# A change to a kernel

A Trainium2 kernel in Tile. Each change is traced through the code before it is run; then its result is given, and at the end why.

## The inputs

From the reference program:

~~~python
D_MODEL = 1024
BATCH = 1
SEQ = 512
DEPTH = 2
D_RNN = 1024
RNN_BLOCKS = 16
RNN_BLOCK = D_RNN // RNN_BLOCKS
CONV_WIDTH = 4
LRU_C = 8.0
N_HEADS = 16
QK_NOPE = 64
QK_ROPE = 32
V_HEAD = 64
Q_LORA = 384
KV_LORA = 256
ROPE_THETA = 10000.0
Q_BLOCK = 128
D_MIX = N_HEADS * V_HEAD
IN_WIDTH = 2 * D_RNN + Q_LORA + KV_LORA + QK_ROPE + 2 * D_MIX
D_FF = 3 * D_MODEL
FFN_CONV_WIDTH = 3
ALPHA = (2 * DEPTH) ** 0.25
BETA = (8 * DEPTH) ** -0.25
EPS = 1e-6
NEG_INF = -1e30
HY_WIDTH = D_MODEL // 4
HY_GROUPS = 4
ATT_WIDTH = D_MODEL // 2
ATT_HEADS = 4
ATT_HEAD_DIM = ATT_WIDTH // (2 * ATT_HEADS)
POOL_WINDOWS = (2, 4, 8, 16)
POOL_WIDTH = D_MODEL - HY_WIDTH - ATT_WIDTH
POOL_GROUP = POOL_WIDTH // len(POOL_WINDOWS)
IN_WIDTH_2 = 3 * HY_WIDTH + 3 * ATT_WIDTH + POOL_WIDTH
ROPE_THETA_2 = 500000.0
ROPE_DIM = ATT_HEAD_DIM // 4
HY_EMB = 33
HY_BANDS = (HY_EMB - 1) // 2
HY_FILTER_HIDDEN = 64
HY_DECAY_TARGET = 1e-2
HY_FAST_DECAY = 0.3
HY_SLOW_DECAY = 1.5
HY_SHIFT = 0.0
def setup_inputs(seed=0):
    out = dict(first_inputs(seed))
    for name, value in second_inputs(seed + 1).items():
        if name != "x":
            out[name + "_2"] = value
    return out
def setup_inputs(seed=0):
    import zlib
    import numpy as np
    out = dict(_drawn_inputs(seed))
    spreads = {}
    factors = {'gx_b': 8.0,
     'ga_b': 27.099,
     'q_norm_g': 8.0,
     'kv_norm_g': 8.0,
     'ffn_conv_b': 3.672,
     'hy_conv_b_2': 3.948,
     'hy_fb1_2': 6.194,
     'hy_freq1_2': 5.392,
     'hy_fb2_2': 4.656,
     'hy_freq2_2': 5.101,
     'att_lq1_2': 7.924,
     'att_lk1_2': 5.522,
     'att_lk2_2': 11.13,
     'att_subln_g_2': 3.466,
     'pool_b_2': 7.706,
     'pool_scale_2': 4.454,
     'moe_bgc_2': 7.952,
     'moe_bgf_2': 25.298,
     'ple_bg_2': 26.165,
     'att_lq2_2': 4.401}
    for name, (base, spread) in spreads.items():
        noise = np.random.default_rng([zlib.crc32(name.encode()), seed]).standard_normal(out[name].shape)
        drawn = base * np.exp(spread * noise) if base else spread * noise
        out[name] = jnp.asarray(drawn.astype(out[name].dtype))
    for name, factor in factors.items():
        out[name] = (out[name] * factor).astype(out[name].dtype)
    return out
~~~

## The kernel

This version passes the check below. Parts that the changes do not touch are left out, as marked.

~~~python
import math
from contextlib import ExitStack
from itertools import chain
import numpy as np
import concourse.bass as bass
import concourse.tile as tile
from concourse import mybir
F32 = mybir.dt.float32
F32R = mybir.dt.float32r
BF16 = mybir.dt.bfloat16
I32 = mybir.dt.int32
AF = mybir.ActivationFunctionType
OP = mybir.AluOpType
AX = mybir.AxisListType
DEPTH = 2
S = 512
D = 1024
P = 128
NT = S // P
# ... lines 20 to 25 left out
        self.parts, self.at, self.n = [], {}, 0
    def add(self, key, a):
        a = np.ascontiguousarray(a)
        self.at[key] = (self.n, a.shape[1])
# ... lines 30 to 32 left out
        return np.ascontiguousarray(np.concatenate(self.parts, axis=1))
def fold(v):
    return np.asarray(v).reshape(-1, P).T
def mtile(w, cols):
    a = w[:, cols]
    k, m = a.shape
    return a.reshape(k // P, P, m).transpose(1, 0, 2).reshape(P, -1)
def lay_out(i):
    A = {}
# ... lines 42 to 46 left out
    win, gates, uq, uk, uv, wup = [], [], [], [], [], []
# ... lines 48 to 51 left out
    for l in range(DEPTH):
# ... lines 53 to 56 left out
        t += [mtile(w, o_kr + np.tile(pe, 4))]
        for m in range(8):
            t += [mtile(w, o + P * m + r) for o in (o_x, o_g, o_a, o_b)]
        win.append(np.stack(t))
        gt = np.zeros((8, P, 2 * P), np.float32)
# ... lines 62 to 65 left out
        gates.append(gt)
        w = g["w_uq"][l]
        t = []
        for m in range(8):
            a, b = 2 * m * 96, (2 * m + 1) * 96
            ev = mtile(w, a + np.concatenate([nope, 64 + pe, 64 + sw]))
            od = mtile(w, b + np.concatenate([64 + pe, 64 + sw, nope]))
            t.append(np.concatenate([ev, od], axis=1))
        uq.append(np.stack(t))
        w = g["w_ukv"][l]
        t = []
        for m in range(8):
            t.append(mtile(w, np.concatenate([2 * m * P + nope, (2 * m + 1) * P + nope])))
        uk.append(np.stack(t).reshape(2, 4, P, 256).transpose(0, 2, 1, 3).reshape(2, P, 1024))
        vc = np.concatenate([h * P + 64 + nope for h in range(16)])
        uv.append(w[:, vc].reshape(2, P, 1024))
        w = g["w_up"][l]
        t = []
        for m in range(24):
            t += [mtile(w, P * m + r), mtile(w, 3072 + P * m + r)]
        wup.append(np.stack(t))
    A["w_in"], A["w_gate"], A["w_uq"], A["w_uk"], A["w_uv"] = map(np.stack, (win, gates, uq, uk, uv))
    A["w_out"] = g["w_out"].reshape(DEPTH, 8, P, D)
    A["w_up"] = np.stack(wup)
    A["w_down"] = g["w_down"].reshape(DEPTH, 24, P, D)
    A["ln"] = np.stack([np.stack([g[n][l] for n in ("ln1_g", "ln1_b", "ln2_g", "ln2_b")])
                        for l in range(DEPTH)]).reshape(DEPTH * 4, 1, D)
    V = Cols()
# ... lines 94 to 109 left out
    lay_out2(g, A, V)
    A["vec"] = V.array()
    A["ident"] = np.eye(P, dtype=np.float32)
    A["mask"] = np.where(rr[:, None] >= rr[None, :], 0.0, NEG).astype(np.float32)
    return A, V.at
# ... lines 115 to 121 stand in the diff
        for h in range(4):
            t += [mtile(w, 1280 + P * h + r), mtile(w, 768 + P * h + r)]
# ... lines 124 to 140 stand in the diff
    pw = np.zeros((DEPTH, P, 2, P), f4)
    for l in range(DEPTH):
        for j in range(4):
            t, o = divmod(j, 2)
            pw[l, 64 * o:64 * o + 64, t, 64 * o:64 * o + 64] = g["pool_w_2"][l, j]
# ... lines 146 to 154 stand in the diff
    f2 = np.zeros((P, P), f4)
    f3 = np.zeros((DEPTH, P, 512), f4)
    for l in range(DEPTH):
        c = slice(64 * l, 64 * l + 64)
        f1[:33, c] = g["hy_fw1_2"][l]
        f2[c, c] = g["hy_fw2_2"][l]
        f3[l, c] = g["hy_fw3_2"][l]
    A["fw1"], A["fw2"], A["fw3"] = f1, f2, f3
    for n in ("hy_fb1_2", "hy_freq1_2", "hy_fb2_2", "hy_freq2_2"):
        V.add(n, g[n].reshape(P, 1))
    for l in range(DEPTH):
# ... lines 166 to 170 left out
        V.add(("pb", l), fold(g["pool_b_2"][l].reshape(-1)))
        V.add(("psc", l), fold(g["pool_scale_2"][l]))
    t = np.linspace(0.0, 1.0, S, dtype=f4)[:, None]
    wpos = (f4(2.0 * math.pi) * np.arange(S, dtype=f4)[:, None] / f4(S)).astype(f4)
    bands = np.linspace(1e-4, 15, 16, dtype=f4)[None, :]
    z = np.concatenate([t, np.cos(wpos * bands), -np.sin(wpos * bands)], axis=-1).astype(f4)
    zT = np.zeros((P, S), f4)
    zT[:33] = z.T
    A["zT"] = zT
    de = np.linspace(math.log(1e-2) / 1.5, math.log(1e-2) / 0.3, 256, dtype=f4)[None, :]
    wd = np.exp(-t * np.abs(de)).astype(f4)
    wb = wd.copy()
    wb[0] = 0.0
    A["wind"] = np.concatenate([wd, wb], axis=1).reshape(4, P, 512)
# ... lines 185 to 189 left out
    a = np.stack([C, Sn]).reshape(2, 4, P, 4, P)
    A["dft"] = a.transpose(3, 2, 1, 0, 4).reshape(4, P, 1024).astype(f4)
    cf = np.full(S, 2.0 / 1024)
    cf[0] = 1.0 / 1024
    IC, IS = np.cos(ph).T * cf[:, None], np.sin(ph).T * cf[:, None]
    IS[0] = alt / 1024
    A["idft"] = np.concatenate([IC, IS], axis=1).reshape(4, P, 1024).astype(f4)
    Z = np.zeros((4, P, P), f4)
    Z[:, :, 0] = alt.reshape(4, P)
    A["alt"] = Z.transpose(1, 0, 2).reshape(P, 512)
    inv = np.power(f4(500000.0), -np.arange(0, 16, 2, dtype=f4) / f4(16)).astype(f4)
    ang = np.arange(S, dtype=f4)[:, None] * inv[None, :]
    C2, S2 = np.ones((P, S), f4), np.zeros((P, S), f4)
    for o in (0, 64):
        C2[o:o + 16] = np.tile(np.cos(ang).T, (2, 1))
        S2[o:o + 8] = -np.sin(ang).T
        S2[o + 8:o + 16] = np.sin(ang).T
    A["C2"], A["S2"] = C2, S2
    pos = np.arange(S)
    rc = np.ones((2, P, S), f4)
    for j, w in enumerate((2, 4, 8, 16)):
        lo, hi = np.clip(pos - w // 2, 0, S - 1), np.clip(pos + w // 2 - 1, 0, S - 1)
        rc[j // 2, 64 * (j % 2):64 * (j % 2) + 64] = (f4(1.0) / (hi - lo + 1).astype(f4))[None, :]
    A["rcnt"] = rc
    A["upper"] = (r[:, None] < r[None, :]).astype(f4)
    io = np.zeros((P, 32 + P), f4)
    for q in range(8):
        io[:, 2 * q:2 * q + 2] = np.stack([r + 1, 0 * r + P * (q % 4)], 1)
    io[:, 16:16 + P] = np.arange(P)
    io[:, 16 + P:] = np.where(np.arange(16) < NS, 2.0 * S, P)
    A["iota"] = io
NE = 18
NS = 3
SLOT = list(range(15)) + [14, 15, 15]
XH = 5
AHEAD = 5
# ... lines 226 to 231 stand in the diff
WORK = "cwtpsbf"
MIX_LO = "q2", "q3", "k2", "k3", "p0", "p1", "x00", "x01"
MIX_SEQ = "k1 q1 a0 k2 b0 q2 a1 k3 b1 q3 a2 p0 b2 a3 p1 b3 x0 x1".split()
MIX_ORDER = (2, 3, 4, 6, 7, 0, 1, 5)
class Stream:
    def __init__(self, k, tag, width, raw, bufs, ahead, pool):
        self.pool = pool
        self.k, self.tag, self.width = k, tag, width
        self.nraw, self.bufs, self.ahead = raw, bufs, ahead
        self.items, self.index = [], {}
# ... lines 242 to 248 left out
        self.raw, self.parts, self.live = {}, {}, 0
        self.lo_engine = lambda n: "gpsimd" if self.items[n][0][0] in ("uq", "uk") else "vector"
    def plan(self, key, ap):
        self.index[key] = len(self.items)
        self.items.append((key, ap))
    def load(self, upto):
        nc = self.k.nc
        while self.dma_at < min(upto, self.end()):
# ... lines 257 to 259 left out
            if self.loads[0] < self.nraw or not self.more():
                kind = 0
                raw = self.pool.tile([P, self.width], F32, name=f"raw{self.tag}", tag=f"raw{self.tag}", bufs=self.nraw)
                raw = [raw[:, :n]]
            elif self.extra is not None and self.loads[1] < XRAW:
                kind = 1
                raw = [self.extra.tile([P, self.width], F32, name="rawx", tag="rawx", bufs=XRAW)[:, :n]]
# ... lines 267 to 283 left out
    def split(self):
# ... lines 285 to 287 left out
        hi = self.pool.tile([P, self.width], F32R, name=f"hi{self.tag}", tag=f"hi{self.tag}", bufs=self.bufs)
# ... lines 289 to 307 left out
    def pump(self, at):
        if self.stop is not None:
            at = min(at, self.stop)
        while self.split_at < min(at, self.end()) and self.live < self.bufs:
            self.split()
    def get(self, key):
        n = self.index[key]
        self.pump(n + 1 + self.ahead)
        if n not in self.parts:
            raise RuntimeError(f"no buffer for {key}")
        return self.parts[n]
    def done(self, key):
        del self.parts[self.index[key]]
        self.live -= 1
def run_all(gen):
    for _ in gen:
        pass
class Kern:
    def __init__(self, ctx, tc, a, at, out):
        self.ctx, self.tc, self.nc, self.a, self.at, self.out = ctx, tc, tc.nc, a, at, out
        self.const = ctx.enter_context(tc.tile_pool(name="const", bufs=1))
        self.wpool = ctx.enter_context(tc.tile_pool(name="wp", bufs=1))
        self.ps = ctx.enter_context(tc.tile_pool(name="ps", bufs=8, space=bass.MemoryType.PSUM))
        self.dram = ctx.enter_context(tc.tile_pool(name="dram", bufs=1, space=bass.MemoryType.DRAM))
        ctx.enter_context(tc.manual_schedule())
        self.bpool = ctx.enter_context(tc.tile_pool(name="bp", bufs=1))
        self.W = Stream(self, "w", 1024, 3, 6, 2, self.wpool)
    def k2(self, dt=F32, name="k2"):
        return self.pool.tile([P, 512], dt, name=name, tag="k2", bufs=self.nk2)
    def b16(self, dt, shape, name="b16"):
        return self.bpool.tile([P] + shape, dt, name=name, tag="b16", bufs=3)
    def bank(self, name="bank"):
        return self.ps.tile([P, 512], F32, name=name, tag="bank", bufs=8)
# ... lines 341 to 349 left out
    def mm3(self, out, lhs, rhs, start, stop):
        mm = self.nc.tensor.matmul
        mm(out, lhsT=lhs[0], rhs=rhs[0], start=start, stop=False)
        mm(out, lhsT=lhs[0], rhs=rhs[1], start=False, stop=False)
        mm(out, lhsT=lhs[1], rhs=rhs[0], start=False, stop=stop)
# ... lines 355 to 380 left out
    def plan(self):
        a, W = self.a, self.W
        for l in range(DEPTH):
            names = ["kv0", "kv1", "q0", "q1", "q2", "kr"] + [f"{c}{m}" for m in range(8) for c in "xgab"]
            for j, n in enumerate(names):
                W.plan(("in", l, n), a["w_in"][l, j])
                if l == 0 and n in ("g1", "g2", "g3", "g4"):
                    q = int(n[1]) - 1
                    W.plan(("dft0", q), a["dft"][q])
            for j in range(2):
                W.plan(("uv", l, j), a["w_uv"][l, j])
            for m in range(8):
                if m % 4 == 0:
                    W.plan(("uk", l, m // 4), a["w_uk"][l, m // 4])
                W.plan(("uq", l, m), a["w_uq"][l, m])
            for j in range(8):
                W.plan(("out", l, j), a["w_out"][l, j])
            for half in range(2):
                for j in range(12):
                    for c in range(2):
                        W.plan(("up", l, 12 * half + j, c), a["w_up"][l, 2 * (12 * half + j) + c])
                for j in range(12):
                    W.plan(("down", l, 12 * half + j), a["w_down"][l, 12 * half + j])
    def constants(self):
# ... lines 405 to 407 left out
        self.ident = c.tile([P, P], F32, name="ident")
# ... lines 409 to 456 left out
        nc.gpsimd.dma_start(pos, bass.AP(tensor=p.tensor, offset=p.offset, ap=[[0, P], [1, S]]))
# ... lines 458 to 484 left out
        g = pool.tile([P, D], F32, name="lng", tag="lng", bufs=2)
# ... lines 486 to 505 left out
    def ln_post(self, t, xt, x):
        nc = self.nc
        for q in range(2):
            pt = self.bank("tp")
            for j in range(4):
                nc.tensor.transpose(pt[:, P * j:P * j + P], x[:, P * (4 * q + j):P * (4 * q + j) + P], self.ident)
            dst = [y[:, 4 * q:4 * q + 4, P * t:P * t + P] for y in xt]
            src = pt.rearrange("p (a b) -> p a b", a=4)
            nc.scalar.copy(dst[0], src)
            nc.vector.tensor_tensor(dst[1], src, dst[0].bitcast(F32), op=OP.subtract)
    def gemm_a(self, out, w, xt, nk=8, m0=0, stride=P, cols=slice(0, S)):
        for k in range(nk):
            o = m0 + k * stride
            self.mm3(out[:, cols], [y[:, o:o + P] for y in w], [y[:, k, cols] for y in xt], k == 0, k == nk - 1)
# ... lines 520 to 536 left out
    def gemm_b_ln(self, keys, lhs, banks, first, resid, x, xt, gb, eps, tail=4, after=lambda t: None, late=()):
# ... lines 538 to 563 left out
    def block1_layer(self, l, xt, x_src):
        nc, W, G = self.nc, self.W, self.G
# ... lines 566 to 638 left out
        def lru(m):
# ... lines 640 to 650 left out
            gb = tile_of(f"g{m}")
# ... lines 652 to 692 left out
        wv = [W.get(("uv", l, j)) for j in range(2)]
# ... lines 694 to 714 left out
        fp = self.tc.tile_pool(name="ffn", bufs=1)
        self.fctx = ExitStack()
        fp = self.fctx.enter_context(fp)
        gb = self.ln_load(4 * l, fp)
# ... lines 719 to 722 left out
        xt = [self.b16(F32R, [8, S], f"xt{s_}") for s_ in range(2)]
# ... lines 724 to 727 left out
        def between(h, j):
            if h == 0 and j == 1:
                self.ln_post(2, xt, x[2])
            if h == 0 and j == 3:
                self.ln_post(3, xt, x[3])
# ... lines 733 to 760 left out
        with self.fctx:
# ... lines 762 to 770 left out
            gb = self.ln_load(4 * l + 2, fp)
            if l + 1 == DEPTH:
                gb = gb + self.ln_load2(0, fp, 2)
# ... lines 774 to 781 left out
    def attention(self, l, ap, kvT, qT, kt, vt, ysum, thb, nope_rows):
        nc, W = self.nc, self.W
# ... lines 784 to 787 left out
        pt = [ap.tile([P, 1408], F32R, name=n) for n in ("pth", "ptl")]
# ... lines 789 to 859 left out
        def trans(h):
            p, _ = Pm.pop(h)
# ... lines 862 to 896 left out
        def merge(m):
            zz = z.pop(m)
            hi, lo = self.k2(F32R, "mgh"), self.k2(F32R, "mgl")
            nc.scalar.activation(hi, zz, AF.Copy, scale=0.5)
# ... lines 901 to 905 left out
        for h in range(NH + 2):
            kb = None
            for c in ORDER:
# ... lines 909 to 915 left out
                elif c == "A" and h < NH:
# ... lines 917 to 931 left out
                elif c == "T" and 1 <= h <= NH:
# ... lines 933 to 936 left out
    def plan2(self):
        a, W = self.a, self.W
        for l in range(DEPTH):
            def tiles(*names):
                order = ["v0", "v1", "x10", "x11", "k0", "q0", "k1", "q1", "k2", "q2", "k3", "q3", "x00", "x01", "p0", "p1"]
                for n in names:
                    W.plan(("in2", l, n), a["w_in2"][l, order.index(n)])
            tiles("v0", "v1", "x10", "x11", "k0", "q0")
            for j in range(4):
                W.plan(("wv2", l, j), a["w_v2"][l, j])
            for name in MIX_SEQ:
                c, j = name[0], int(name[1])
                if c in "ab":
                    n = {"a": "dft", "b": "idft"}[c]
                    W.plan((n, l, j), a[n][j])
                else:
# ... lines 953 to 963 stand in the diff
            for e in range(NE + 1):
                if e in LOOP_PLE:
                    ple(LOOP_PLE[e])
                for n, b, m in (("e13", e, 4), ("e2", e - 1, 2)):
                    if 0 <= b < NE and (n, SLOT[b]) not in seen:
                        seen.add((n, SLOT[b]))
                        for j in range(m):
                            W.plan((n, l, m * SLOT[b] + j), a["w_" + n][l, m * b + j] if b < NS else None)
            ple(3)
# ... lines 973 to 991 left out
    def filters(self, fp):
# ... lines 993 to 1004 left out
        for n, (w, fb, fr) in enumerate(((f1, "hy_fb1_2", "hy_freq1_2"), (f2, "hy_fb2_2", "hy_freq2_2"))):
# ... lines 1006 to 1052 left out
        for n in range(4):
            w = self.W.get(("dft0", n))
            bc = self.bank("kc")
            for t in range(4):
                o = 2 * t * P
                self.mm3(bc, [y[:, o:o + P] for y in w], [y[:, t] for y in hp], t == 0, t == 3)
# ... lines 1059 to 1064 left out
            kt = [self.k2(name="kt") for _ in range(DEPTH)]
            for l in range(DEPTH):
                c = slice(256 * l, 256 * l + 256)
                nc.scalar.copy(kt[l][:, 0:256], bc[:, c])
# ... lines 1069 to 1078 left out
            for t in range(4):
                o = (2 * t + 1) * P
                self.mm3(bs, [y[:, o:o + P] for y in w], [y[t] for y in hm], t == 0, t == 3)
            self.W.done(("dft0", n))
            for l in range(DEPTH):
                c = slice(256 * l, 256 * l + 256)
                nc.scalar.copy(kt[l][:, 256:512], bs[:, c])
# ... lines 1086 to 1090 left out
            if n == 0:
# ... lines 1092 to 1099 left out
                nc.gpsimd.tensor_tensor(self.hsc, self.hsc, self.eps[:, 2:3].to_broadcast([P, 4]), op=OP.pow)
# ... lines 1101 to 1104 left out
    def constants2(self):
# ... lines 1106 to 1109 left out
        q.dma_start(self.S2, a["S2"])
        lm = self.k2(name="lm")
        ap = a["lam"]
        q.dma_start(lm, bass.AP(tensor=ap.tensor, offset=ap.offset, ap=[[0, P], [1, 512]]))
        self.iota = c.tile([P, a["iota"].shape[1]], F32, name="iota")
# ... lines 1115 to 1123 stand in the diff
        self.lam = c.tile([P, 8], F32, name="lamc")
        self.sg = c.tile([P, DEPTH], F32, name="sgc")
        def rest():
            nc.vector.tensor_copy(self.upper, up[:, :P])
            nc.vector.memset(self.onesb, 1.0)
            nc.scalar.copy(self.onesr, self.ones)
            v = lm.rearrange("p (l s n d) -> p l s n d", l=2, s=2, n=2)
            pr = self.k2(name="lmp")
            pv = pr[:, :256].rearrange("p (l n d) -> p l n d", l=2, n=2)
            nc.vector.tensor_tensor(pv, v[:, :, 0], v[:, :, 1], op=OP.mult)
            lam = self.lam
            nc.vector.tensor_reduce(lam[:, 0:4], pr[:, :256].rearrange("p (a d) -> p a d", a=4), axis=AX.X, op=OP.add)
# ... lines 1136 to 1142 left out
    def row_load(self, r, t):
        a = self.a["rows2"]
        self.nc.sync.dma_start(t, bass.AP(tensor=a.tensor, offset=a.offset + r * D, ap=[[0, P], [1, D]]))
    def ln_load2(self, row, pool, nb=1):
        g = pool.tile([P, D], F32, name="lng", tag="lng", bufs=2)
        b = pool.tile([P, D], F32, name="lnb", tag="lnb", bufs=nb)
        self.row_load(row, g)
        self.row_load(row + 1, b)
        return g, b
    def block2_mixer(self, l, xt, banks4):
        nc, W = self.nc, self.W
        pre = dict(zip(["v0", "v1", "x10", "x11"], banks4))
        mix = [None] * 8
        def tile_of(n):
            if n in pre:
                return pre.pop(n)
            w = W.get(("in2", l, n))
            b = self.bank("in2")
            self.gemm_a(b, w, xt)
            W.done(("in2", l, n))
            return b
        def conv3(b, j, name):
            y = self.k2(name=name)
            nc.scalar.activation(y, b, AF.Identity, bias=self.v(("hb", l), j), scale=self.v(("hw", l, 1), j))
# ... lines 1167 to 1170 left out
        for j in range(2):
# ... lines 1172 to 1174 left out
            vx.append(y)
# ... lines 1176 to 1186 left out
        half = [slice(0, 64), slice(64, 128)]
# ... lines 1188 to 1225 left out
        wv = [W.get(("wv2", l, j)) for j in range(4)]
# ... lines 1227 to 1360 left out
        def pv(h):
# ... lines 1362 to 1365 left out
            nc.scalar.copy(o, b)
# ... lines 1367 to 1369 left out
            nc.gpsimd.tensor_tensor(e, e, self.eps[:, 1:2].to_broadcast([P, 4]), op=OP.mult)
# ... lines 1371 to 1374 left out
        def norm_end(h):
# ... lines 1376 to 1378 left out
            mix[MIX_ORDER.index(2 + h)] = (self.k2(F32R, "mxh"), self.k2(F32R, "mxl"))
            self.split(*mix[MIX_ORDER.index(2 + h)], o)
        front, back = {}, {}
        def at(n, key, f, arg, g=None):
            front[n] = key, f, arg
            if g is not None:
                back.setdefault(n + 1, []).append((g, arg))
                if g is pool_sums:
                    back.setdefault(n + 3, []).append((pool_mid, arg))
        kinds = {"k": (ktile, kback), "q": (qtile, qback), "a": (fta, ftback), "b": (ftb, None), "p": (pool_tile, pool_sums),
                 "x": (hy_end, None)}
        for n, name in enumerate(MIX_SEQ):
            c, j = name[0], int(name[1])
            key = {"a": ("dft", l, j), "b": ("idft", l, j), "x": ("in2", l, f"x0{j}")}.get(c, ("in2", l, name))
            at(n, key, kinds[c][0], j, kinds[c][1])
        back.setdefault(17, []).append((pool_end, 0))
# ... lines 1395 to 1398 left out
        for n in range(19):
            for o in WORK:
                if o == "c" and 0 <= n - 1 < 16:
                    combine(n - 1)
                if o == "w" and n in front:
                    W.get(front[n][0])
# ... lines 1405 to 1410 left out
                if o == "b":
                    for f, arg in back.get(n, []):
# ... lines 1413 to 1416 left out
    def block2_layer(self, l, x, xt, banks4):
        nc, W = self.nc, self.W
        W.lo_engine = lambda n: "gpsimd" if W.items[n][0][0] == "dft" or W.items[n][0][-1] in MIX_LO else "vector"
        with self.tc.tile_pool(name="att2", bufs=1) as self.ap:
            mix, late = self.block2_mixer(l, xt, banks4)
# ... lines 1422 to 1440 stand in the diff
            banks = [[self.bank("acc") for _ in range(2)] for _ in range(NT - 1)]
            def resid(t, c, b):
                nc.vector.scalar_tensor_tensor(x[t][:, c], x[t][:, c], ALPHA, b, op0=OP.mult, op1=OP.add)
            pT = [self.k2(F32R, "pTh") for _ in range(2)], [self.k2(F32R, "pTl") for _ in range(2)]
            def p_split():
                for k in range(2):
                    nc.scalar.mul(pT[0][k], praw[k], 0.5)
                    nc.vector.scalar_tensor_tensor(pT[1][k], praw[k], 0.5, pT[0][k].bitcast(F32),
                                                   op0=OP.mult, op1=OP.subtract)
                nc.scalar.copy(pbg[0:1], brow[0:1])
                nc.scalar.copy(blo[32:33], brow[32:33])
                nc.vector.tensor_tensor(pbg[32:33], brow[32:33], blo[32:33].bitcast(F32), op=OP.subtract)
            late[LP] = (lambda f: lambda: (f(), p_split()))(late[LP])
            self.gemm_b_ln([("out2", l, j) for j in order], mix, banks, True, resid, x, xt, gb, 1, late=late,
                           after=lambda t: nc.gpsimd.dma_start(self.hrow[P * t:P * t + P, :], x[t]))
            xt = self.moe(l, mp, xall, x, xt, pT, pbg, gb)
        return x, xt
# ... lines 1458 to 1499 stand in the diff
            else:
                eng.tensor_scalar(x[t], x[t], ALPHA, None, op0=OP.mult)
            nc.gpsimd.dma_start(self.yg[P * t:P * t + P, :], x[t])
# ... lines 1503 to 1523 stand in the diff
        W.ahead = 2
        gi, tab = next(route)
        X, XT, A2, AT = {}, {}, {}, {}
        def gather(y, row):
            nc.gpsimd.memset(y, 0.0)
            nc.gpsimd.indirect_dma_start(
                out=y, out_offset=None, in_=self.hrow, in_offset=bass.IndirectOffsetOnAxis(ap=row, axis=0),
                bounds_check=S - 1, oob_is_err=False)
        def load(e, row=None):
            X[e] = mp.tile([P, D], F32, name="xe", tag="t4", bufs=4)
            gather(X[e], gi[:, e:e + 1] if row is None else row)
        def store(e, y, row=None):
            nc.gpsimd.indirect_dma_start(
                out=self.yg, out_offset=bass.IndirectOffsetOnAxis(ap=gi[:, e:e + 1] if row is None else row, axis=0),
# ... lines 1538 to 1540 left out
        W.pump(W.index["e13", l, 2] + 1)
        mid = [ple_mid(*p) for p in pe]
        next(route)
# ... lines 1544 to 1546 left out
        def xtrans(e):
            xx = X.pop(e)
            XT[e] = [], []
            for q in range(2):
                b = self.bank("xT")
                for j in range(4):
                    k = 4 * q + j
                    nc.tensor.transpose(b[:, P * j:P * j + P], xx[:, P * k:P * k + P], self.ident)
                hi, lo = self.k2(F32R, "xeh"), self.k2(F32R, "xel")
                self.split(hi, lo, b)
                XT[e][0].append(hi)
                XT[e][1].append(lo)
        def g1(e, wget, wdone, mid=lambda: None):
            b = self.bank("g1")
            for k in range(8):
# ... lines 1562 to 1565 left out
                self.mm3(b, [XT[e][s_][k // 4][:, o:o + P] for s_ in range(2)], w, k == 0, k == 7)
# ... lines 1567 to 1572 left out
        def atrans(e):
            t = A2.pop(e)
            b = self.bank("aTe")
            for j in range(2):
                nc.tensor.transpose(b[:, P * j:P * j + P], t[:, 256 + P * j:256 + P * j + P], self.ident)
# ... lines 1578 to 1580 left out
        def g2(e, wget, row=None, w=None):
# ... lines 1582 to 1584 left out
            for h in range(2):
                b = self.bank("g2")
                for k in range(2):
                    self.mm3(b, [s_[:, P * k:P * k + P] for s_ in a_], wget(k, h), k == 0, k == 1)
# ... lines 1589 to 1592 left out
        def w13(b):
            def get(k):
                o = 512 * (k % 2)
                return [y[:, o:o + 512] for y in W.get(("e13", l, 4 * SLOT[b] + k // 2))]
            def done(k):
                if k % 2 and leaves(b):
                    W.done(("e13", l, 4 * SLOT[b] + k // 2))
                    W.pump(W.split_at + (b >= SLOT[-1]))
            return get, done
        def w2(b):
            return lambda k, h: [y[:, 512 * h:512 * h + 512] for y in W.get(("e2", l, 2 * SLOT[b] + k))]
        def define(s_):
            ex = nc.sync.value_load(tab[0:1, 8 + s_:9 + s_], min_val=0, max_val=15)
            for n, w, m in (("e13", a["w_e13"], 4), ("e2", a["w_e2"], 2)):
                for j in range(m):
                    src = w[l, bass.ds(ex * m + j, 1)].rearrange("a p f -> (a p) f")
                    W.items[W.index[n, l, m * s_ + j]] = ((n, l, m * s_ + j), src)
            W.fence = W.index["e13", l, 4 * s_ + 4] if s_ < 15 else W.stop + (3 if l + 1 < DEPTH else 0)
        for s_ in range(NS, AHEAD):
            define(s_)
        pe.append(ple_pe(1, 1))
        xtrans(0)
        ple_add(*ple_mid(*pe[3]))
        for e in range(NE + 1):
# ... lines 1617 to 1620 left out
            if e in LOOP_PLE:
                for pr in range(2):
                    ple_add(*ple_mid(*ple_pe(LOOP_PLE[e], pr)))
# ... lines 1624 to 1629 left out
            if e == 0:
                wpl = next(route)
# ... lines 1632 to 1635 left out
            if e + 1 < NE:
                xtrans(e + 1)
            if e > 0:
                g2(e - 1, w2(e - 1))
                if leaves(e - 1):
# ... lines 1641 to 1647 stand in the diff
        xo = X["o"]
        with tc.If(nb > 0):
            with tc.For_i(0, nb, 1) as i:
                ex = nc.sync.value_load(tab[0:1, bass.ds(i + 1, 1)], min_val=0, max_val=15)
                row = mp.tile([P, 2], I32, name="rowo", tag="rowo", bufs=1)
                nc.vector.tensor_copy(row[:, 0:1], gi[:, bass.ds(i + NE + 1, 1)])
                nc.vector.tensor_copy(row[:, 1:2], gi[:, bass.ds(i + NE, 1)])
                wrow = mp.tile([P, 1], F32, name="wrowo", tag="wrowo", bufs=1)
                nc.vector.tensor_copy(wrow, wpl[:, bass.ds(i + NE, 1)])
# ... lines 1657 to 1660 left out
                for j in range(6):
                    pool, tag, n = ((mp, "rawx", XRAW), (mp, "t4", 4))[j % 3 // 2]
                    raw = pool.tile([P, D], F32, name="wo", tag=tag, bufs=n)
                    src = a["w_e13"][l, bass.ds(ex * 4 + j, 1)] if j < 4 else a["w_e2"][l, bass.ds(ex * 2 + j - 4, 1)]
                    nc.sync.dma_start(raw, src.rearrange("a p f -> (a p) f"))
                    if j < 3:
                        w = [self.wpool.tile([P, D], F32R, name=n_, tag=n_, bufs=6) for n_ in ("hiw", "low")]
# ... lines 1668 to 1673 left out
                    part.append(w)
# ... lines 1675 to 1677 left out
        W.fence = W.stop = None
        last = l + 1 == DEPTH
        def norm(t):
            self.ln_pre(x[t], gb, 1)
            if last:
                nc.sync.dma_start(self.out[P * t:P * t + P, :], x[t])
            else:
                nc.gpsimd.dma_start(self.xspill[P * t:P * t + P, :], x[t])
        for t in range(NT):
# ... lines 1687 to 1707 stand in the diff
            tail(t)
            if t == 1 and not last:
                W.pump(W.index[keys[3]] + 1)
                self.ln_post(0, xt, x[0])
                self.ln_post(1, xt, x[1])
        W.ahead = 2
# ... lines 1714 to 1716 left out
    def route(self, l, mp, lb):
        nc = self.nc
        V = nc.vector
        cnt = [0]
        def T(*shape, dt=F32):
            cnt[0] += 1
            n = int(np.prod(shape))
            t = mp.tile([P, n], dt, name=f"rt{cnt[0]}", tag=f"rt{cnt[0]}", bufs=1)
            names = "abcd"[:len(shape)]
# ... lines 1726 to 1739 stand in the diff
        def first_max(v, m):
            ge, ix, oh = T(NT, 4), T(NT), T(NT, 4)
            V.tensor_tensor(ge, v, b4(m), op=OP.is_ge)
            V.scalar_tensor_tensor(ge, ge, -8.0, i4b, op0=OP.mult, op1=OP.add)
            V.tensor_reduce(ix, ge, axis=AX.X, op=OP.min)
            V.tensor_tensor(oh, i4, b4(ix), op=OP.is_equal)
            return oh
        def softmax(v):
            m, d, s_ = T(NT), T(NT, 4), T(NT)
            V.tensor_reduce(m, v, axis=AX.X, op=OP.max)
            V.tensor_tensor(d, v, b4(m), op=OP.subtract)
            nc.scalar.activation(d, d, AF.Exp)
            V.tensor_reduce(s_, d, axis=AX.X, op=OP.add)
# ... lines 1753 to 1755 left out
        pg = softmax(L[:, :, 0:4])
        gw = T(NT)
        V.tensor_reduce(gw, pg, axis=AX.X, op=OP.max)
        G = first_max(pg, gw)
        fl = L[:, :, 4:20].rearrange("p t (g j) -> p t g j", g=4)
        pr = T(NT, 4, 4)
        gb = G[:, :, :, None].to_broadcast([P, NT, 4, 4])
        V.tensor_tensor(pr, fl, gb, op=OP.mult)
        fs = T(NT, 4)
        V.tensor_reduce(fs, pr.rearrange("p t g j -> p t j g"), axis=AX.X, op=OP.add)
        pf = softmax(fs)
        wt = T(8)
        w1, w2 = wt[:, 0:4], wt[:, 4:8]
        V.tensor_reduce(w1, pf, axis=AX.X, op=OP.max)
        H1 = first_max(pf, w1)
        V.scalar_tensor_tensor(pf, H1, -2.0, pf, op0=OP.mult, op1=OP.add)
        V.tensor_reduce(w2, pf, axis=AX.X, op=OP.max)
        H2 = first_max(pf, w2)
        O = T(2, NT, 16)
        for c, H in enumerate((H1, H2)):
            V.tensor_tensor(O[:, c].rearrange("p t (g j) -> p t g j", g=4), gb,
                            H[:, :, None, :].to_broadcast([P, NT, 4, 4]), op=OP.mult)
        sm = T(NT)
        Ob = T(NT, 16, dt=BF16)
        V.tensor_tensor(Ob, O[:, 0], O[:, 1], op=OP.add)
        V.tensor_tensor(sm, w1, w2, op=OP.add)
# ... lines 1782 to 1791 left out
        R = T(NT * 16 + 16)
# ... lines 1793 to 1799 left out
        V.tensor_scalar(more, tot, 128.0, None, op0=OP.is_gt)
        V.tensor_tensor_scan(c, self.onesb[:, 0:16], ov, 0.0, op0=OP.mult, op1=OP.add)
        V.scalar_tensor_tensor(more, tot, 256.0, more, op0=OP.is_gt, op1=OP.add)
        V.scalar_tensor_tensor(ab, c, 2.0, ov, op0=OP.is_le, op1=OP.mult)
        V.scalar_tensor_tensor(more, tot, 384.0, more, op0=OP.is_gt, op1=OP.add)
        V.scalar_tensor_tensor(nt, c, 2.0, no16, op0=OP.min, op1=OP.subtract)
        V.tensor_tensor(nb, more, ab, op=OP.subtract)
        y1 = T(1)
        V.tensor_scalar(y1, c[:, 15:16], 2.0, -15.0, op0=OP.min, op1=OP.add)
        V.scalar_tensor_tensor(y, c, 2.0, nt, op0=OP.min, op1=OP.add)
        V.tensor_tensor_scan(pb, self.onesb[:, 0:16], nb, 0.0, op0=OP.mult, op1=OP.add)
        V.scalar_tensor_tensor(y, y, y1, ab, op0=OP.subtract, op1=OP.mult)
        slot = T(16)
        V.tensor_tensor(slot, y, nt, op=OP.subtract)
# ... lines 1814 to 1832 left out
        V.scalar_tensor_tensor(pos, slot, 15.0, slot, op0=OP.is_ge, op1=OP.add)
        u, z = T(16), T(16)
        V.scalar_tensor_tensor(u, pb, NE - 1.0, nb, op0=OP.add, op1=OP.subtract)
        V.tensor_tensor(u, u, pos, op=OP.subtract)
        V.tensor_tensor(z, ab, u, op=OP.mult)
        V.scalar_tensor_tensor(d1, u, 1.0, z, op0=OP.add, op1=OP.subtract)
        V.scalar_tensor_tensor(d2, z, 1.0, ab, op0=OP.add, op1=OP.subtract)
# ... lines 1840 to 1854 left out
        V.tensor_reduce(nf, far, axis=AX.X, op=OP.add)
# ... lines 1856 to 1862 left out
        NB = NE + 8
# ... lines 1864 to 1889 left out
        V.tensor_tensor(tk, tk, no, op=OP.add)
# ... lines 1891 to 1902 left out
        wp = T(NB)
        V.tensor_reduce(wp, bq[:, :3 * NB].rearrange("p (v b) -> p b v", v=3), axis=AX.X, op=OP.add)
        yield wp
    def scratch(self):
        self.hrow = self.dram.tile([S, D], F32, name="hrow")
        self.yg = self.dram.tile([S, D], F32, name="yg")
# ... lines 1909 to 1940 left out
        xt = xt0
# ... lines 1942 to 1953 left out
        x, xt = self.state
# ... lines 1955 to 1960 left out
    def tail_between(self, x, xt):
        def between(h, j):
            if h == 0 and j == 1:
                self.ln_post(2, xt, x[2])
            if h == 0 and j == 3:
                self.ln_post(3, xt, x[3])
# ... lines 1967 to 1970 left out
def kernel(**inputs):
    import concourse.bacc as bacc
    from concourse.bass_utils import run_bass_kernel_spmd
    arrays, at = lay_out(inputs)
# ... lines 1975 to 1983 left out
~~~

## The check

Each version is built for the chip and then run in the instruction-level simulator with its race detector on. The run must end, and the outputs must be finite and agree with the reference within bounds. A version can fail by a data race, a semaphore race, a deadlock, NaN or inf, wrong values, a read of memory that it has not written, or a refusal by the build. The simulator fills memory that was never written with NaN and refuses most reads of bytes that still belong to an earlier tile. Tile gives a tile its slot at its first write; tiles of one tag take their slots in the order in which the code first writes them, while other ready work may be reordered; a deadlock over slots is found when the kernel is built.

## Change 1, to the kernel above

~~~diff
--- before.py
+++ after.py
@@ -115,7 +115,7 @@
 def lay_out2(g, A, V):
     f4 = np.float32
     r = np.arange(P)
-    win, wv, router, e13, ple, plp = [], [], [], [], [], []
+    win, wv, e13, ple, ple3, plp = [], [], [], [], [], []
     for l in range(DEPTH):
         w = g["w_in_2"][l]
         t = [mtile(w, o + r) for o in (512, 640, 256, 384)]
@@ -124,17 +124,19 @@
         t += [mtile(w, o + r) for o in (0, 128, 2304, 2432)]
         win.append(np.stack(t))
         wv.append(w[:, 1792:2304].reshape(4, 2, P, 512).transpose(0, 2, 1, 3).reshape(4, P, 1024))
-        rt = np.zeros((D, P), f4)
-        rt[:, 0:4] = g["moe_wgc_2"][l]
-        rt[:, 4:20] = g["moe_wgf_2"][l]
-        router.append(mtile(rt, r))
         w = np.concatenate([g["moe_w1_2"][l], g["moe_w3_2"][l]], axis=-1)
         e13.append(w.reshape(16, 4, 2, P, 512).transpose(0, 1, 3, 2, 4).reshape(64, P, 1024))
-        w = g["ple_wg_2"][l].reshape(2, 4, P, 4, 256)
-        ple.append(w.transpose(3, 0, 2, 1, 4).reshape(8, P, 1024))
-        w = g["ple_wp_2"][l].reshape(2, P, 2, 2, 256)
-        plp.append(w.transpose(2, 3, 1, 0, 4).reshape(4, P, 512))
-    A["w_in2"], A["w_v2"], A["w_rt"], A["w_e13"], A["w_pg"], A["w_pp"] = map(np.stack, (win, wv, router, e13, ple, plp))
+        w = np.concatenate([g["moe_wgc_2"][l], g["moe_wgf_2"][l], g["ple_wg_2"][l]], axis=1)
+        ple.append(w[:, :768].reshape(2, 4, P, 3, 256).transpose(3, 0, 2, 1, 4).reshape(6, P, 1024))
+        t = np.zeros((9, P, 276), f4)
+        t[:8] = w[:, 768:].reshape(8, P, 276)
+        ple3.append(t.reshape(3, 3, P, 276).transpose(0, 2, 1, 3).reshape(3, P, 828))
+        w = g["ple_wp_2"][l].reshape(2, P, D)
+        t = np.zeros((4, P, 552), f4)
+        for q in range(4):
+            t[q, :, :2 * GW[q]] = w[:, :, GC[q]:GC[q] + GW[q]].transpose(1, 0, 2).reshape(P, -1)
+        plp.append(t)
+    A["w_in2"], A["w_v2"], A["w_e13"], A["w_pg"], A["w_pg3"], A["w_pp"] = map(np.stack, (win, wv, e13, ple, ple3, plp))
     A["w_e2"] = g["moe_w2_2"].reshape(DEPTH, 32, P, D)
     A["w_out2"] = g["w_out_2"].reshape(DEPTH, 8, P, D)
     A["pT"] = np.stack([g["p_2"][l, 0].T.reshape(2, P, S).transpose(1, 0, 2).reshape(P, 2 * S) for l in range(DEPTH)])
@@ -146,9 +148,9 @@
     A["pool_w"] = pw.reshape(DEPTH, P, 2 * P)
     rows = [g["ln0_g_2"], g["ln0_b_2"]]
     for l in range(DEPTH):
-        rows += [g[n][l] for n in ("ln1_g_2", "ln1_b_2", "ln2_g_2", "ln2_b_2", "ple_bg_2")]
+        rows += [g[n][l] for n in ("ln1_g_2", "ln1_b_2", "ln2_g_2", "ln2_b_2")]
     A["rows2"] = np.stack(rows)
-    A["rt_b"] = np.stack([np.concatenate([g["moe_bgc_2"][l], g["moe_bgf_2"][l]]) for l in range(DEPTH)])
+    A["pl_b"] = np.stack([np.concatenate([g[n][l] for n in ("moe_bgc_2", "moe_bgf_2", "ple_bg_2")]) for l in range(DEPTH)])
     A["lam"] = np.stack([np.concatenate([g[n][l] for n in ("att_lq1_2", "att_lq2_2", "att_lk1_2", "att_lk2_2")])
                          for l in range(DEPTH)]).reshape(1, DEPTH * 256)
     f1 = np.zeros((P, P), f4)
@@ -226,6 +228,9 @@
 XRAW = 2
 HOFF = 11
 LOOP_PLE = {8: 2}
+NR = 20
+GW = (236, 256, 256, 276)
+GC = (0, 236, 492, 748)
 ORDER = "ZQqABSNPKTtM"
 LP = 3
 NE2 = 9
@@ -953,11 +958,13 @@
                     tiles(f"x0{j}" if c == "x" else name)
             for j in MIX_ORDER:
                 W.plan(("out2", l, j), a["w_out2"][l, j])
-            W.plan(("rt", l), a["w_rt"][l])
             def ple(q):
-                W.plan(("pp", l, q), a["w_pp"][l, q])
-                for j in range(2):
-                    W.plan(("pg", l, 2 * q + j), a["w_pg"][l, 2 * q + j])
+                if q:
+                    W.plan(("pp", l, q), a["w_pp"][l, q][:, :2 * GW[q]])
+                for j in range(2 if q < 3 else 3):
+                    W.plan(("pg", l, q, j), a["w_pg"][l, 2 * q + j] if q < 3 else a["w_pg3"][l, j][:, :276 * (3 - j // 2)])
+                if q == 0:
+                    W.plan(("pp", l, q), a["w_pp"][l, q][:, :2 * GW[q]])
             ple(0)
             ple(1)
             seen = set()
@@ -1115,9 +1122,6 @@
         q.dma_start(self.iota, a["iota"])
         up = self.k2(name="upf")
         q.dma_start(up[:, :P], a["upper"])
-        self.rtb = c.tile([P, DEPTH, 20], F32, name="rtb")
-        ap = a["rt_b"]
-        q.dma_start(self.rtb.rearrange("p a b -> p (a b)"), bass.AP(tensor=ap.tensor, offset=ap.offset, ap=[[0, P], [1, 20 * DEPTH]]))
         self.upper = c.tile([P, P], BF16, name="upper")
         self.onesb = c.tile([P, P], BF16, name="onesb")
         self.onesr = c.tile([P, P], F32R, name="onesr")
@@ -1422,19 +1426,18 @@
         order = MIX_ORDER
         with self.tc.tile_pool(name="moe", bufs=1) as mp:
             W.extra = mp
-            gb = self.ln_load2(2 + 5 * l, mp)
+            gb = self.ln_load2(2 + 4 * l, mp)
             xall = self.b16(F32, [NT, D], "x")
             x = [xall[:, t] for t in range(NT)]
             praw = [self.k2(name="pTr") for _ in range(2)]
             for k in range(2):
                 nc.sync.dma_start(praw[k], self.a["pT"][l][:, S * k:S * k + S])
-            pbg = mp.tile([P, D], F32R, name="plebg", tag="lng", bufs=2)
-            brow = mp.tile([P, D], F32, name="plebr", tag="t4", bufs=4)
-            blo = mp.tile([P, D], F32R, name="plebh", tag="t4", bufs=4)
-            rows = self.a["rows2"]
+            pbg = mp.tile([P, NR + D], F32R, name="plebg", tag="lng", bufs=2)
+            brow = mp.tile([P, NR + D], F32, name="plebr", tag="t4", bufs=4)
+            blo = mp.tile([P, NR + D], F32R, name="plebh", tag="t4", bufs=4)
             for p in (0, 32):
-                nc.sync.dma_start(brow[p:p + 1], rows[2 + 5 * l + 4:2 + 5 * l + 5])
-            nc.gpsimd.memset(pbg[0:33].bitcast(F32), 0.0)
+                nc.sync.dma_start(brow[p:p + 1], self.a["pl_b"][l:l + 1])
+            nc.gpsimd.memset(pbg.bitcast(F32), 0.0)
             for t in range(NT):
                 nc.sync.dma_start(x[t], self.xspill[P * t:P * t + P, :])
             xt = [self.b16(F32R, [8, S], f"xt{s_}") for s_ in range(2)]
@@ -1458,42 +1461,46 @@
     def moe(self, l, mp, xall, x, xt, pT, pbg, gb):
         nc, W = self.nc, self.W
         tc = self.tc
-        w = W.get(("rt", l))
-        lb = self.bank("rt")
-        self.gemm_a(lb, w, xt, cols=slice(0, 256))
+        width = [NR + GW[0], *GW[1:]]
+        per = [4, 4, 4, 3]
         def ple_p(o, q, t):
             wp = W.get(("pp", l, q))
             for k in range(2):
-                c = 256 * k
-                self.mm3(o, [y[k][:, P * t:P * t + P] for y in pT], [y[:, c:c + 256] for y in wp], k == 0, k == 1)
+                c = GW[q] * k
+                self.mm3(o, [y[k][:, P * t:P * t + P] for y in pT], [y[:, c:c + GW[q]] for y in wp], k == 0, k == 1)
         def ple_g(o, q, t):
-            wg = [W.get(("pg", l, 2 * q + j)) for j in range(2)]
-            nc.tensor.matmul(o, lhsT=self.onesr[0:33], rhs=pbg[0:33, 256 * q:256 * q + 256], start=True, stop=False)
+            n, at = width[q], 256 * q
+            wg = [W.get(("pg", l, q, j)) for j in range((8 + per[q] - 1) // per[q])]
+            nc.tensor.matmul(o, lhsT=self.onesr, rhs=pbg[:, at:at + n], start=True, stop=False)
             for k in range(8):
-                c = 256 * (k % 4)
-                self.mm3(o, [y[:, k, P * t:P * t + P] for y in xt], [y[:, c:c + 256] for y in wg[k // 4]], False, k == 7)
+                c = n * (k % per[q])
+                self.mm3(o, [y[:, k, P * t:P * t + P] for y in xt], [y[:, c:c + n] for y in wg[k // per[q]]], False, k == 7)
         def ple_done(q):
-            for j in range(2):
-                W.done(("pg", l, 2 * q + j))
+            for j in range((8 + per[q] - 1) // per[q]):
+                W.done(("pg", l, q, j))
         half = [slice(0, 256), slice(256, 512)]
-        def ple_pe(q, pr):
-            bg, bp = self.bank("plg"), self.bank("plp")
+        def ple_bank(q, pr, bg, between=lambda: None):
+            bp = self.bank("plp")
             for s_ in range(2):
                 ple_g(bg[:, half[s_]], q, 2 * pr + s_)
-                ple_p(bp[:, half[s_]], q, 2 * pr + s_)
+            between()
+            for s_ in range(2):
+                ple_p(bp[:, 256 * s_:256 * s_ + GW[q]], q, 2 * pr + s_)
             if pr == 1:
                 W.done(("pp", l, q))
                 ple_done(q)
             return q, pr, bg, bp
+        def ple_pe(q, pr):
+            return ple_bank(q, pr, self.bank("plg"))
         v3 = lambda y: y.rearrange("p (a b) -> p a b", a=2)
         def ple_mid(q, pr, bg, bp):
-            g = self.k2(name="plt")
-            nc.scalar.activation(g, bg, AF.Tanh, scale=0.5)
-            nc.vector.scalar_tensor_tensor(g, g, 1.0, bp, op0=OP.add, op1=OP.mult)
+            g = v3(self.k2(name="plt"))[:, :, 0:GW[q]]
+            nc.scalar.activation(g, v3(bg)[:, :, width[q] - GW[q]:width[q]], AF.Tanh, scale=0.5)
+            nc.vector.scalar_tensor_tensor(g, g, 1.0, v3(bp)[:, :, 0:GW[q]], op0=OP.add, op1=OP.mult)
             return q, pr, g
         def ple_add(q, pr, g):
-            rows = self.yg[2 * P * pr:2 * P * pr + 2 * P, 256 * q:256 * q + 256]
-            nc.gpsimd.dma_start(rows.rearrange("(a p) c -> p a c", a=2), v3(g), accum_op=OP.add)
+            rows = self.yg[2 * P * pr:2 * P * pr + 2 * P, GC[q]:GC[q] + GW[q]]
+            nc.gpsimd.dma_start(rows.rearrange("(a p) c -> p a c", a=2), g, accum_op=OP.add)
         def spill(t, eng):
             if eng is nc.scalar:
                 eng.mul(x[t], x[t], ALPHA)
@@ -1503,21 +1510,18 @@
             W.spots.append(x[t])
         W.halves = XH
         W.spots = list(gb)
-        W.stop = W.index["pg", l, 7] + 1
+        W.stop = W.index["pg", l, 3, 2]
         W.fence = W.index["e13", l, 4 * NS]
         spill(0, nc.gpsimd)
-        pe = [ple_pe(0, 0)]
-        self.ln_post(2, xt, x[2])
+        lb = [self.bank("plg") for _ in range(2)]
+        pe = [ple_bank(0, 0, lb[0], lambda: self.ln_post(2, xt, x[2]))]
         self.ln_post(3, xt, x[3])
-        self.gemm_a(lb, w, xt, cols=slice(256, 512))
-        W.done(("rt", l))
         route = self.route(l, mp, lb)
-        next(route)
+        pe.append(ple_bank(0, 1, lb[1], lambda: next(route)))
         spill(1, nc.scalar)
         spill(2, nc.scalar)
         spill(3, nc.scalar)
-        W.pump(W.index["pg", l, 3] + 1)
-        pe.append(ple_pe(0, 1))
+        W.pump(W.index["pg", l, 1, 1] + 1)
         next(route)
         W.ahead = 0
         pe.append(ple_pe(1, 0))
@@ -1641,7 +1645,7 @@
                     for k in range(2):
                         W.done(("e2", l, 2 * SLOT[e - 1] + k))
         for j in range(2):
-            self.row_load(2 + 5 * l + 2 + j, gb[j])
+            self.row_load(2 + 4 * l + 2 + j, gb[j])
         W.pump(W.stop)
         assert W.loads[1:] == [0, 0, 0]
         nb = nc.values_load(tab[0:1, 0:1], min_val=0, max_val=7)
@@ -1687,21 +1691,25 @@
             nc.sync.dma_start(x[t], self.yg[P * t:P * t + P, :])
         keys = [("in2", l + 1, n) for n in ("v0", "v1", "x10", "x11")]
         W.ahead = 0
-        bp, bg = [[self.bank(n) for _ in range(2)] for n in ("plp", "plg")]
+        n = GW[3]
+        bp, bg = [[self.bank(b)[:, :n] for _ in range(NT)] for b in ("plp", "plg")]
         for t in range(NT):
-            ple_p(bp[t // 2][:, half[t % 2]], 3, t)
+            ple_p(bp[t], 3, t)
         W.done(("pp", l, 3))
+        gate = [None] * NT
+        def gates(t):
+            ple_g(bg[t], 3, t)
+            gate[t] = g = self.k2(name="plt")[:, :n]
+            nc.scalar.activation(g, bg[t], AF.Tanh, scale=0.5)
+            nc.vector.scalar_tensor_tensor(g, g, 1.0, bp[t], op0=OP.add, op1=OP.mult)
         def tail(t):
-            g = self.k2(name="plt")[:, :256]
-            nc.scalar.activation(g, bg[t // 2][:, half[t % 2]], AF.Tanh, scale=0.5)
-            nc.vector.scalar_tensor_tensor(g, g, 1.0, bp[t // 2][:, half[t % 2]], op0=OP.add, op1=OP.mult)
-            nc.vector.tensor_tensor(x[t][:, D - 256:], g, x[t][:, D - 256:], op=OP.add)
+            nc.vector.tensor_tensor(x[t][:, D - n:], gate[t], x[t][:, D - n:], op=OP.add)
             norm(t)
         if not last:
             W.lo_engine = lambda n: "gpsimd"
             W.pump(W.index[keys[2]] + 1)
         for t in range(NT):
-            ple_g(bg[t // 2][:, half[t % 2]], 3, t)
+            gates(t)
         ple_done(3)
         xt = None if last else [self.b16(F32R, [8, S], f"xt{s_}") for s_ in range(2)]
         for t in range(NT):
@@ -1726,14 +1734,9 @@
             if len(shape) == 1:
                 return t
             return t.rearrange(f"p ({' '.join(names)}) -> p {' '.join(names)}", **{names[i]: shape[i] for i in range(len(shape) - 1)})
-        lt = self.k2(name="lt")
-        nc.scalar.copy(lt, lb)
-        pt = self.bank("ltT")
-        for t in range(NT):
-            nc.tensor.transpose(pt[:, P * t:P * t + P], lt[:, P * t:P * t + P], self.ident)
-        L = T(NT, 20)
-        V.tensor_tensor(L, pt.rearrange("p (a b) -> p a b", a=NT)[:, :, 0:20],
-                        self.rtb[:, l:l + 1].to_broadcast([P, NT, 20]), op=OP.add)
+        L = T(NT, NR)
+        for j, b in enumerate(lb):
+            V.tensor_copy(L[:, 2 * j:2 * j + 2], b.rearrange("p (a b) -> p a b", a=2)[:, :, 0:NR])
         i4, i4b = self.iota[:, None, 16:20].to_broadcast([P, NT, 4]), self.iota[:, None, 24:28].to_broadcast([P, NT, 4])
         def b4(v):
             return v[:, :, None].to_broadcast([P, NT, 4])
~~~

### Trace

1. Hunks in order.
 - `lay_out2`: router and PLE gate weights are joined into 1044 columns, as `w_pg` (6 tiles of 1024) and `w_pg3` (3 of 828). `w_pp` is padded to 552. `rows2` has 4 rows per layer, and `pl_b` has 1044 values per layer.
 - Constants: `NR`, `GW`, `GC`.
 - `plan2`: `rt` goes, the `pg` keys gain an index, and `pp 0` moves behind its gates.
 - `constants2`: `rtb` goes.
 - `block2_layer`: `pbg`, `brow`, `blo` grow to 1044 columns (tags `lng`, `t4`), and `pbg` is cleared on all partitions.
 - `moe`: unequal widths, `ple_bank`, `W.stop`, and order around `route`.
 - Expert end: row index 2+4l+2.
 - Tail: eight banks and four `gate` tiles.
 - `route`: logits come straight from two PSUM banks.

2. Do the weight tiles match the reads? `w[:, :768].reshape(2, 4, P, 3, 256).transpose(3, 0, 2, 1, 4)` puts quarter q, half j at index 2q+j, with row block k at column 256(k%4). `ple_g` uses n = 256 and `wg[k // per[q]]`: for q=0, k=0 reads tile 0 column 0, and k=5 reads tile 1 column 256. For q=3, n = 276 and per = 3: k=0 is tile 0 column 0, k=4 is tile 1 column 276, k=7 is tile 2 column 276. The plan cuts tile 2 to 276·(3−1) = 552 columns, and k=7 ends at 552. The fit is exact. The tile count (8+3−1)//3 = 3 matches `range(3)`, and (8+4−1)//4 = 2.

3. Do column groups cover the outputs? The bias slices start at 256q: 0..256, 256..512, 512..768, 768..1044. Minus the 20 logits they are PLE columns 0..236, 236..492, 492..748, 748..1024, which are `GC` and `GW`. The sum 236+256+256+276 is 1024. `w_pp` holds 2·GW columns (472, 512, 512, 552), and k=1 starts at GW. The tail adds at `D - n` = 748. No gap or overlap.

4. Are the bias rows written? `pl_b[l:l+1]` has 4+16+1024 = 1044 values, and `brow` is 1044 wide. Row 0 of `pbg` gets the rounded value and row 32 the remainder. The matmul now contracts all 128 partitions with `self.onesr`. Would rows 1..31 or 33..127 bring NaN? `nc.gpsimd.memset(pbg.bitcast(F32), 0.0)` covers the whole tile, and `nc.scalar.copy(self.onesr, self.ones)` fills the ones. The copies write full rows through unchanged lines, and each starts inputs and output on partition 0 or 32. The memset is in SBUF, legal for GpSimd.

5. Row indices: `rows2` is 2 + 4·DEPTH = 10 rows. Layer 1 loads rows 6, 7 and then 8, 9. All are in bounds and name ln1 and ln2.

6. Stream order. For q=0 the gets are pg0, pg1, then pp0 after `between`, which is the new plan order. With ahead 2, the get of pp0 splits at most pp1 and pg(1,0): live is 5 of 6. After q=0 is done, `W.pump(W.index["pg", l, 1, 1] + 1)` leaves pp1, pg10, pg11; the pump for e13 index 2 adds three, giving 6. No get is starved.

7. Is `W.stop = W.index["pg", l, 3, 2]` one tile short? It is exclusive. At the last pump pp3, pg30 and pg31 are live: three of six `hiw` slots. The overflow loop takes wpool pairs for `j < 3`, three more, total 6. Stopping one later would have made 7, so this setting is required. pg32 is split after `W.fence = W.stop = None`. In the non-last layer pp3 is done first, then the pump to `keys[2]` adds pg32, v0, v1, x10 to pg30, pg31: exactly 6. `W.get` of pg32 finds its part. In the last layer the get itself pumps pg32, live 3. After `ple_done(3)` three remain, and x11 makes 4.

8. Does `assert W.loads[1:] == [0, 0, 0]` hold? The fence is stop+3 in layer 0, so three loads are outstanding, now pg32, v0, v1. Between the e13 start and the stop, item counts are as before: ple(2) three, ple(3) three before the stop. Three loads fit `nraw` = 3. Some of the selecting lines are left out, as is how a load split into halves treats widths 828, 552 or 472; the printed slice `[:, :n]` is general. This cannot be settled further.

9. PSUM groups. `ple_bank` finishes half 0 of `bg` (start to stop) before half 1 starts. The Trainium skill's PSUM page says a start clears the bits of the whole bank but not data; half 0 is complete by then, so it survives. The transposes in `between` go to other banks, and the route work there writes to no bank. `ple_p` writes `bp` later, again group after group. q=0 fills 20+236 = 256 columns of the half.

10. Does the early xt read see written columns? `ple_bank(0, 0, ...)` reads t=0,1 before `ln_post(2)`; the removed router gemm read the same columns 0..256 there. t=2,3 are read in the second call, after `self.ln_post(3, xt, x[3])`.

11. Route input. `next(route)` runs after both gate halves of `lb[1]`; `lb[0]` was finished before. The copy takes columns 0..20 of each half: bank j gives tiles 2j, 2j+1, which matches tokens 2·pr+s. Layout [P, NT, 20] is what `L[:, :, 0:4]` and `4:20` expect. The bias is already in the sum. `ple_mid` starts at `width[q] - GW[q]` = 20 for q=0, skipping the logits. Precision is again three products, plus a bias in two parts.

12. Could banks deadlock? At the first `next(route)` lb0, bp0 and lb1 are held, leaving five. Later three pairs hold six until `ple_mid`, as before. `self.bank("plp")` is called before `between`, but takes its slot at its first write. In the tail four `bp` and four `bg` fill all 8; each pair's readers are in `gates(t)`, which follows its matmuls at once, so the later `tp` banks come after releases.

13. Do four held `gate` tiles exhaust `k2`? The expert loop already holds four pT tiles and four XT for an expert. In the tail XT is gone: four pT plus four gates is no more than that. Outputs are [P,276] of 512, within a tile and a bank. Each gate op has one PSUM tensor input (`bp[t]`), legal for VectorE.

14. The yg accumulation writes columns 0..236, 236..492, 492..748 from `g`, shape [P, 2, GW], matching the rearranged rows. It runs on gpsimd, as accumulation requires, and the DRAM tile is tracked.

15. Space: with slots padded to 32 bytes, `t4` grows 4·96 = 384 bytes and `lng` 192; `rtb` returns 160. Growth is small and the total cannot be formed.

16. Weighing. No printed line leads to a failure. The riskiest new access is pg32 behind the stop: six parts live exactly, closed by `W.done(("pp", l, 3))` before the pump. What remains is the unseen load code with odd widths and about 416 net bytes. The forecast is that it passes.

Verdict before the run: it passes the check (chance of passing: 82 in 100).

### Result

The version passed the check.

## Why change 1 passed

A near version deadlocked:

~~~text
DeadlockException: Deadlock detected!
Tile hiw_18693 (needed by I-18642, BassTileConditionalBlock from kernel.py::1653) is waiting for a slot of tag 'hiw' (without tag= or offset=, a tile's tag is its name) of pool 'wp' (bufs=6); only 4 of that tag's slots are held (by hiw_18546, hiw_18558, hiw_18616, hiw_18622), but this control-flow block can't start until as many are free as its body uses.
If the tiles on a line above must be live at the same time, raise bufs= for their tag or give some of them another tag.
  line 1983, in kernel: with tile.TileContext(nc) as tc:
~~~

From that version to this one:

~~~diff
--- before.py
+++ after.py
@@ -1511,5 +1511,5 @@
         W.halves = XH
         W.spots = list(gb)
-        W.stop = W.index["pg", l, 3, 2] + 1
+        W.stop = W.index["pg", l, 3, 2]
         W.fence = W.index["e13", l, 4 * NS]
         spill(0, nc.gpsimd)
~~~

The change could most easily have broken on the six `hiw` slots when the overflow block starts. Quarter 3 now has four weight parts: `pp 3` and three `pg` tiles. `W.pump(W.stop)` splits everything below the exclusive `W.stop` before `with tc.If(nb > 0)`, and nothing releases quarter 3 until the tail. The block takes three more `hiw` tiles (`if j < 3`), and it cannot start until that many slots are free.

`W.stop = W.index["pg", l, 3, 2]` leaves `pp 3`, `pg 3,0` and `pg 3,1` live: 3 + 3 = 6. The near version's `+ 1` also splits `pg 3,2`: 4 + 3 = 7. Its message says the same: four slots held of `bufs=6`, and a block that waits until as many are free as its body uses. That block rule comes from the message, the counts from the code. Before the change quarter 3 had three parts, so the old `+ 1` fitted.

The tile kept back is split after `W.fence = W.stop = None`. `W.done(("pp", l, 3))` comes first, so in the non-last layer `W.pump(W.index[keys[2]] + 1)` reaches exactly six: `pg 3,0` to `pg 3,2`, `v0`, `v1`, `x10`. The near version fails at build, so nothing of it reaches a chip.

The trace in hindsight. The forecast was right. Step 7 decided it: three live parts plus three for the block make six, and one more makes seven, which is the near version's deadlock with four slots held. Step 8 left the load code open, including odd widths and halved loads; the pass settles that for the simulator. Step 13 rested on left-out lines: the printed code gives neither the value of `nk2` nor the place where `XT[e]` is released, so its comparison was partly a guess. Step 15 formed no space total; the build's acceptance settles it. The banks counted in step 12 and the outstanding loads of step 8 also held in the run. Nothing was run on a chip.

To carry over. When a change splits a streamed weight into more tiles, recount the parts still live where a control-flow block starts and add the slots its body takes from the same tag. Then check that any tile held back is split only after a release makes room.
